# A change to a kernel

A Trainium2 kernel in Tile for eight cores. Each change is traced through the code before it is run; then its result is given, and at the end why.

## The inputs

From the reference program:

~~~python
D_MODEL = 1024
BATCH = 1
SEQ = 256
DEPTH = 2
GRID_W = 64
CTX_LEN = 256
N_MIXERS = 2
N_POOL_LAYERS = (DEPTH + 1) // 2
N_DELTA_LAYERS = DEPTH // 2
NORM_EPS = 1e-6
POOL_WINDOWS = (2, 4, 8, 16)
N_POOL_GROUPS = 4
POOL_GROUP = D_MODEL // N_POOL_GROUPS
DN_HEADS = 8
DN_HEAD_DIM = D_MODEL // DN_HEADS
DN_CONV = 5
DN_CHUNK = 64
PEER_HEADS = 8
PEER_KEY_DIM = 256
PEER_N_KEYS = 128
PEER_N_EXPERTS = PEER_N_KEYS ** 2
PEER_TOPK = 16
PEER_BLOCK = 128
kernel_name = "hybrid_pool_deltanet_peer_dit"
_drawn_inputs = setup_float32
def setup_float32(seed: int = 0) -> dict:
    key = jax.random.key(0)
    ks = jax.random.split(key, 24)
    D = D_MODEL
    f32 = jnp.float32
    nrm = lambda k, shape, s: jax.random.normal(k, shape, f32) * s
    dt = jnp.exp(jax.random.uniform(ks[13], (N_DELTA_LAYERS, 2, DN_HEADS), f32,
                                    minval=float(np.log(1e-3)), maxval=float(np.log(1e-1))))
    return {
        "x": nrm(ks[0], (BATCH, SEQ, D), 1.0),
        "c": nrm(ks[1], (BATCH, D), 1.0),
        "ctx": nrm(ks[2], (BATCH, CTX_LEN, D), 1.0),
        "c_ctx": nrm(ks[3], (D,), 1.0),
        "mod_w": nrm(ks[4], (DEPTH, D, 6 * D), 0.5 * D ** -0.5),
        "mod_b": nrm(ks[5], (DEPTH, 6 * D), 0.02),
        "norm1_g": 1.0 + nrm(ks[6], (DEPTH, D), 0.02),
        "norm2_g": 1.0 + nrm(ks[7], (DEPTH, D), 0.02),
        "pool_w": nrm(ks[8], (N_POOL_LAYERS, N_POOL_GROUPS, POOL_GROUP, POOL_GROUP), POOL_GROUP ** -0.5),
        "pool_scale": 1.0 + nrm(ks[9], (N_POOL_LAYERS, D), 0.1),
        "dn_w_in": nrm(ks[10], (N_DELTA_LAYERS, D, 4 * D + 4 * DN_HEADS), D ** -0.5),
        "dn_conv_w": nrm(ks[11], (N_DELTA_LAYERS, DN_CONV, 3 * D), DN_CONV ** -0.5),
        "dn_a_log": jnp.log(jax.random.uniform(ks[12], (N_DELTA_LAYERS, 2, DN_HEADS), f32, minval=1.0, maxval=16.0)),
        "dn_dt_bias": dt + jnp.log(-jnp.expm1(-dt)),
        "dn_norm_g": 1.0 + nrm(ks[14], (N_DELTA_LAYERS, DN_HEAD_DIM), 0.02),
        "dn_w_out": nrm(ks[15], (N_DELTA_LAYERS, D, D), D ** -0.5),
        "peer_wq": nrm(ks[16], (DEPTH, D, PEER_HEADS * PEER_KEY_DIM), D ** -0.5),
        "peer_keys": nrm(ks[17], (DEPTH, PEER_HEADS, 2, PEER_N_KEYS, PEER_KEY_DIM // 2), (PEER_KEY_DIM // 2) ** -0.5),
        "peer_u": nrm(ks[18], (DEPTH, PEER_N_EXPERTS, D), D ** -0.5),
        "peer_v": nrm(ks[19], (DEPTH, PEER_N_EXPERTS, D), 0.5),
        "final_g": 1.0 + nrm(ks[20], (D,), 0.02),
    }
def setup_float32(seed=0):
    import zlib
    import numpy as np
    out = dict(_drawn_inputs(seed))
    spreads = {}
    factors = {'ctx': 3.055,
     'c_ctx': 4.378,
     'norm1_g': 4.146,
     'norm2_g': 3.287,
     'dn_norm_g': 8.0,
     'final_g': 2.952}
    for name, (base, spread) in spreads.items():
        noise = np.random.default_rng([zlib.crc32(name.encode()), seed]).standard_normal(out[name].shape)
        drawn = base * np.exp(spread * noise) if base else spread * noise
        out[name] = __import__('jax').numpy.asarray(drawn.astype(out[name].dtype))
    for name, factor in factors.items():
        out[name] = (out[name] * factor).astype(out[name].dtype)
    return out
def setup_inputs():
    return {k: jnp.asarray(v).astype(jnp.bfloat16) for k, v in setup_float32(0).items()}
~~~

## The kernel

This version passes the check below. Parts that the changes do not touch are left out, as marked.

~~~python
import numpy as np
import ml_dtypes
import concourse.bass as bass
from concourse import mybir
BF = mybir.dt.bfloat16
F32 = mybir.dt.float32
U32 = mybir.dt.uint32
ACT = mybir.ActivationFunctionType
ALU = mybir.AluOpType
AX = mybir.AxisListType
GROUPS = [list(range(8))]
EPS = 1e-6
NEG = -1.0e30
DBG = None
GA = 4
def input_shard_spec():
    allc = ("core_a", "core_b", "hbm")
    return {
        "mod_w": (None, None, allc),
        "mod_b": (None, allc),
        "peer_wq": (None, None, allc),
        "peer_keys": (None, allc, None, None, None),
        "peer_u": (None, allc, None),
        "peer_v": (None, allc, None),
    }
def _pool_mats():
    out = np.zeros((4, 2, 256, 256), np.float64)
    for wi, w in enumerate((2, 4, 8, 16)):
        def box(n):
            m = np.zeros((n, n))
            for t in range(n):
                lo, hi = max(t - w // 2, 0), min(t - w // 2 + w, n)
                m[t, lo:hi] = 1.0 / (hi - lo)
            return m
        out[wi, 0] = np.kron(box(4), box(64)) - np.eye(256)
        out[wi, 1] = box(256) - np.eye(256)
    t = out.transpose(0, 1, 3, 2).reshape(4, 2, 2, 128, 256)
    return np.ascontiguousarray(t.transpose(3, 0, 1, 2, 4)).reshape(128, -1).astype(ml_dtypes.bfloat16)
SLOTS = [(0, 1, 16, 0), (1, 1, 8, 16), (2, 2, 5, 24), (4, 4, 3, 34), (8, 8, 1, 46)]
NSLOT = 54
def _consts_bf():
    i = np.arange(128)
    ident = np.eye(128)
    iota = np.tile(i[None], (128, 1))
# ... lines 45 to 57 left out
def _consts_f():
    i = np.arange(128)
    ident = np.eye(128)
    tri_f = (i[:, None] <= i[None]).astype(np.float64)
    tri_b = (i[:, None] >= i[None]).astype(np.float64)
    ones = np.ones((128, 128))
    return np.ascontiguousarray(np.concatenate([ident, tri_f, tri_b, ones], 1)).astype(np.float32)
def _bc(ap, dim, n):
    shape = list(ap.shape)
    v = ap.unsqueeze(dim)
    shape.insert(dim, n)
    return v.to_broadcast(shape)
def kernel(tc, ins, outs):
    nc = tc.nc
    out = outs[0]
    pid = nc.partition_id()
    def dbg(name, ap):
        if DBG is not None:
            DBG(name, ap)
    from contextlib import ExitStack
    es = ExitStack()
    const = es.enter_context(tc.sbuf_pool(name="const", bufs=1))
    wp = es.enter_context(tc.sbuf_pool(name="weights", bufs=1))
    pers = es.enter_context(tc.sbuf_pool(name="pers", bufs=1))
    work = es.enter_context(tc.sbuf_pool(name="work", bufs=2))
    ps = es.enter_context(tc.psum_pool(name="ps", bufs=4))
    accp = es.enter_context(tc.psum_pool(name="accp", bufs=1))
    def psum(name="ps"):
        return ps.tile([128, 512], F32, name=name, tag="ps")
    def psum_bf(name="psb"):
        return ps.tile([128, 1024], BF, name=name, tag="ps")
    cin = const.tile([16, 128], BF, name="cin")
    nc.sync.dma_start(out=cin[0:8, :], in_=ins["c"][0, :].rearrange("(k p) -> k p", p=128))
    nc.scalar.dma_start(out=cin[8:16, :], in_=ins["c_ctx"][:].rearrange("(k p) -> k p", p=128))
    cb_np = _consts_bf()
    cbd = nc.inline_tensor(cb_np, name="cbf")
    cb = const.tile([128, 400], BF, name="cb")
    nc.scalar.dma_start(out=cb[:], in_=cbd[:, 0:400])
    identb, iotab, onesb, sel = cb[:, 0:128], cb[:, 128:256], cb[:, 256:384], cb[:, 384:400]
    modwt = wp.tile([128, 16384], BF, name="modwt", tag="vt")
    modws = modwt[:, 0:12288].rearrange("p (l k c) -> p l k c", l=2, k=8)
    for k in range(2):
        nc.sync.dma_start(out=modws[:, 0, 4 * k:4 * k + 4], in_=ins["mod_w"][0, 512 * k:512 * k + 512].rearrange("(k p) c -> p k c", p=128))
    modb = const.tile([12, 128], BF, name="modb")
    nc.sync.dma_start(out=modb[:], in_=ins["mod_b"][:, :].rearrange("l (j c) -> (l j) c", c=128))
    xin = pers.tile([128, 4, 1024], BF, name="xin", tag="slP0")
    xs = pers.tile([128, 4, 1024], BF, name="xs", tag="slP1")
    xT = pers.tile([128, 8, 512], BF, name="xT", tag="slQ0")
    pT = pers.tile([128, 8, 512], BF, name="pT", tag="slQ1")
    pm = pers.tile([128, 4, 2, 2, 256], BF, name="pm", tag="slR0")
    sq = pers.tile([128, 8, 512], BF, name="sq", tag="slR1")
    nc.sync.dma_start(out=xin[:, 0:2, :], in_=ins["x"][0].rearrange("(a p) d -> p a d", p=128))
    nc.sync.dma_start(out=xin[:, 2:4, :], in_=ins["ctx"][0].rearrange("(a p) d -> p a d", p=128))
    grow = const.tile([48, 128], BF, name="grow")
    nc.sync.dma_start(out=grow[0:16, :], in_=ins["norm1_g"][:, :].rearrange("l (k p) -> (l k) p", p=128))
    nc.sync.dma_start(out=grow[16:32, :], in_=ins["norm2_g"][:, :].rearrange("l (k p) -> (l k) p", p=128))
    nc.sync.dma_start(out=grow[32:40, :], in_=ins["pool_scale"][0, :].rearrange("(k p) -> k p", p=128))
    nc.sync.dma_start(out=grow[40:48, :], in_=ins["final_g"][:].rearrange("(k p) -> k p", p=128))
    cf_np = _consts_f()
    cfd = nc.inline_tensor(cf_np, name="cff")
    cf = const.tile([128, cf_np.shape[1]], F32, name="cf")
    identf, trif, trib, onesf = [cf[:, i * 128:(i + 1) * 128] for i in range(4)]
    pm_np = _pool_mats()
    pmd = nc.inline_tensor(pm_np, name="poolm")
    nc.sync.dma_start(out=pm[:], in_=pmd[:, :].rearrange("p (w s k t) -> p w s k t", w=4, s=2, k=2))
    nc.sync.dma_start(out=cf[:, 0:128], in_=cfd[:, 0:128])
    poolw = pers.tile([128, 4, 2, 256], BF, name="poolw", tag="hT")
    wq, keysT, uT, vt, kraw, uraws = {}, {}, {}, {}, {}, {}
    def load_wq(l):
        wq[l] = wp.tile([128, 8, 256], BF, name=f"wq{l}", tag="wq")
        nc.sync.dma_start(out=wq[l][:], in_=ins["peer_wq"][l].rearrange("(k p) c -> p k c", p=128))
        kr = work.tile([128, 2, 128], BF, name="kraw", tag="kraw")
        nc.sync.dma_start(out=kr[:], in_=ins["peer_keys"][l, 0].rearrange("p k d -> k p d"))
        kraw[l] = kr
    def keys_T(l):
        kr = kraw[l]
        kp = psum_bf("kps")
        for p in range(2):
            nc.tensor.transpose(kp[:, p * 128:(p + 1) * 128], kr[:, p, :], identb)
        keysT[l] = wp.tile([128, 2, 128], F32, name=f"keysT{l}", tag="keysT")
        nc.vector.tensor_copy(keysT[l][:], kp[:, 0:256].rearrange("d (p k) -> d p k", p=2))
    def load_u(l, es_=range(16), on_act=lambda e: e % 2 == 1):
        if l not in uT:
            uT[l] = wp.tile([128, 8, 2048], BF, name=f"uT{l}", tag="uT")
        for e in es_:
            if (l, e) in uraws:
                raw = uraws[l, e]
            else:
                raw = work.tile([128, 1024], BF, name="uraw", tag="uraw", bufs=3)
                nc.sync.dma_start(out=raw[:], in_=ins["peer_u"][l, e * 128:(e + 1) * 128, :])
            tp = psum_bf("ups")
            for k in range(8):
                nc.tensor.transpose(tp[:, k * 128:(k + 1) * 128], raw[:, k * 128:(k + 1) * 128], identb)
            dst = uT[l][:, :, e * 128:(e + 1) * 128]
            src = tp[:].rearrange("d (k e) -> d k e", k=8)
            if on_act(e):
                nc.scalar.copy(dst, src)
            else:
                nc.vector.tensor_copy(dst, src)
    def load_v(l):
        vt[l] = wp.tile([128, 16, 1024], BF, name=f"vt{l}", tag="vt")
        for g in range(8):
            nc.sync.dma_start(out=vt[l][:, 2 * g:2 * g + 2, :],
                              in_=ins["peer_v"][l, g * 256:(g + 1) * 256, :].rearrange("(e p) d -> p e d", p=128))
    def silu_from(dst, src, shape, tag):
        e = work.tile(shape, F32, name="sl_e", tag="sl", bufs=1)
        nc.scalar.activation(e[:], src, ACT.Exp, scale=-1.0)
        nc.vector.tensor_scalar(e[:], e[:], 1.0, None, ALU.add)
        nc.vector.reciprocal(e[:], e[:])
        nc.vector.tensor_tensor(dst, src, e[:], ALU.mult)
    cps = psum_bf("cps")
    nc.tensor.transpose(cps[:, 0:16], cin[:], identb[0:16, 0:16])
    ccol = const.tile([128, 16], F32, name="ccol")
    nc.vector.tensor_copy(ccol[:], cps[:, 0:16])
    sc = const.tile([128, 2, 8], BF, name="sc")
    silu_from(sc[:].rearrange("p s k -> p (s k)"), ccol[:], [128, 16], "c")
    iota16 = const.tile([128, 128, 16], BF, name="iota16")
    nc.gpsimd.tensor_copy(iota16[:], _bc(iotab, 2, 16))
    modsT = [None, None]
    gcol = const.tile([128, 48], F32, name="gcol")
    bcol = const.tile([128, 12], F32, name="bcol")
# ... lines 179 to 181 left out
    def gain_cols():
        bps = psum_bf("bps")
        nc.tensor.transpose(bps[:, 0:12], modb[:], identb[0:12, 0:12])
        nc.vector.tensor_copy(bcol[:], bps[:, 0:12])
    def gate_bulk(t):
        nc.vector.tensor_copy(poolw[:, 0, 0, 0:1], t[:, 5, 0:1])
        nc.sync.dma_start(out=poolw[:], in_=ins["pool_w"][0].rearrange("g (k p) o -> p g k o", p=128))
    def mods(l):
        mp = psum("mps")
        for j in range(6):
            for k in range(8):
                nc.tensor.matmul(mp[:, 2 * j:2 * j + 2], modws[:, l, k, j * 128:(j + 1) * 128], sc[:, :, k], start=(k == 0), stop=(k == 7))
        if l == 0:
            gain_cols()
        mrow = const.tile([128, 6, 2], F32, name=f"mrow{l}")
        nc.vector.tensor_tensor(mrow[:], mp[:, 0:12].rearrange("p (j s) -> p j s", s=2), _bc(bcol[:, 6 * l:6 * l + 6], 2, 2), ALU.add)
        if l == 0:
            gate_bulk(mrow)
        mall = pers.tile([128, 8, 12], F32, name=f"mall{l}")
        with tc.collective(replica_groups=GROUPS, shared_outs=[mall[:]], sems=1) as cc:
            (rs,) = cc.sems
            inc = cc.remote_dma_broadcast_einops(mall[:], mrow[:].rearrange("p j s -> p (j s)"), remote_sem=rs, repeat="R p c -> S p R c")
            cc.wait_inc(rs, inc, acquire=[mall[:]])
        modsT[l] = mall[:].rearrange("p r c -> p (r c)").rearrange("p (m k s) -> p s m k", m=6, s=2)
    T = 512
    epsc = const.tile([128, 1], F32, name="epsc")
    nc.vector.memset(epsc[:], EPS)
    ss = const.tile([128, 4], F32, name="ss")
    def rsqrt_ms(dst, src, n):
        nc.scalar.activation(dst, src, ACT.Sqrt, scale=1.0 / n, bias=epsc[0:dst.shape[0], :])
        nc.vector.reciprocal(dst, dst)
    def affine_cols(l, which, gains):
        a = pers.tile([128, 2, 8], F32, name=f"aff{l}{which}")
        m = modsT[l]
        nc.vector.tensor_scalar(a[:], m[:, :, which + 1, :], 1.0, None, ALU.add)
        nc.vector.tensor_tensor(a[:], a[:], _bc(gains, 1, 2), ALU.mult)
        return a, m[:, :, which, :]
    def score_bias(l, b, ns):
        bb = pers.tile([128, ns, 8], BF, name=f"bb{l}")
# ... lines 221 to 226 left out
        qb = pers.tile([128, 2, 2], F32, name=f"qb{l}")
# ... lines 228 to 230 left out
        for st in range(ns):
            for p in range(2):
                nc.tensor.matmul(sbp[:, (st * 2 + p) * 128:(st * 2 + p + 1) * 128], qb[:, p, st:st + 1].to_broadcast([128, 128]),
                                 keysT[l][:, p, :], start=True, stop=True)
        sb = pers.tile([128, 2, 256], F32, name=f"sb{l}", tag="sb")
        nc.vector.tensor_copy(sb[:, 0:ns, :], sbp[:, 0:ns * 256].rearrange("t (s c) -> t s c", s=ns))
        yield sb
    def q_step(l, qps, hu_k, k):
        for p in range(2):
            nc.tensor.matmul(qps[p][:, 0:hu_k.shape[-1]], wq[l][:, k, p * 128:(p + 1) * 128], hu_k, start=(k == 0), stop=(k == 7))
    def finish_scores(l, ntile, qps, sqs, sb, rs_bc):
        n = ntile * 128
        qT = work.tile([128, 2, 512], F32, name="qT", tag="w4")
        nc.scalar.copy(qT[:, 0, 0:n], qps[0][:, 0:n])
        nc.vector.tensor_copy(qT[:, 1, 0:n], qps[1][:, 0:n])
        ssc = accp.tile([128, 512], F32, name="ssc", tag="acc10")
        for a in range(ntile):
            for k in range(8):
                nc.tensor.matmul(ssc[:, a:a + 1], sqs(k)[:, a * 128:(a + 1) * 128], onesb[:, 0:1], start=(k == 0), stop=(k == 7))
        rc = pers.tile([128, 4], F32, name=f"rc{l}")
        rsqrt_ms(rc[:, 0:ntile], ssc[:, 0:ntile], 1024)
        S = pers.tile([128, 4, 2, 128], F32, name="S", tag="S")
        for a2_ in range(ntile // 2):
            sp = psum("sp")
            for a in range(2):
                for p in range(2):
                    nc.tensor.matmul(sp[:, (a * 2 + p) * 128:(a * 2 + p + 1) * 128],
                                     qT[:, p, (2 * a2_ + a) * 128:(2 * a2_ + a + 1) * 128], keysT[l][:, p, :], start=True, stop=True)
            for a in range(2):
                t = 2 * a2_ + a
                nc.vector.scalar_tensor_tensor(S[:, t, :, :].rearrange("t p k -> t (p k)"), sp[:, a * 256:(a + 1) * 256], rc[:, t:t + 1],
                                               sb[:, a2_, :], ALU.mult, ALU.add)
        rbp = accp.tile([128, 512], F32, name="rbp", tag="acc11")
        for a in range(ntile):
            nc.tensor.matmul(rbp[:, a * 128:(a + 1) * 128], rc[:, a:a + 1].to_broadcast([128, 128]), identf, start=True, stop=True)
        nc.scalar.copy(rs_bc[:, 0:n], rbp[:, 0:n])
        dbg(f"S{l}", S[:, 0:ntile])
        return S
    man = tc.manual_schedule(engines={mybir.EngineType.PE, mybir.EngineType.DVE, mybir.EngineType.Activation})
    man.__enter__()
    mods(0)
    rstd0 = const.tile([128, 4], F32, name="rstd0")
    for a in (0, 2):
        nc.scalar.activation(xs[:, a, :], xin[:, a, :], ACT.Square, accum_out=ss[:, a:a + 1])
        nc.vector.scalar_tensor_tensor(xs[:, a + 1, :], xin[:, a + 1, :], 1.0, xin[:, a + 1, :], ALU.mult, ALU.mult,
                                       accum_out=ss[:, a + 1:a + 2])
    def x_transpose(k):
        tp = psum_bf("xtp")
        for a in range(4):
            nc.tensor.transpose(tp[:, a * 128:(a + 1) * 128], xin[:, a, k * 128:(k + 1) * 128], identb)
        if k < 4:
            nc.vector.tensor_copy(xT[:, k, :], tp[:, 0:512])
        else:
            nc.scalar.copy(xT[:, k, :], tp[:, 0:512])
    for k in range(4):
        x_transpose(k)
    rsqrt_ms(rstd0[:], ss[:], 1024)
    for a in range(4):
        nc.vector.tensor_scalar(xs[:, a, :], xin[:, a, :], rstd0[:, a:a + 1], None, ALU.mult)
    for k in range(4, 8):
        x_transpose(k)
    gcol_ps = psum_bf("gps")
    nc.tensor.transpose(gcol_ps[:, 0:48], grow[:], identb[0:48, 0:48])
    nc.vector.tensor_copy(gcol[:], gcol_ps[:, 0:48])
    def pool_mm(k):
        pp = accp.tile([128, 512], F32, name="pp", tag=f"acc{(k // 2) % 2}{k % 2}")
        for s in range(2):
            for kk in range(2):
                nc.tensor.matmul(pp[:, s * 256:(s + 1) * 256], xs[:, 2 * s + kk, k * 128:(k + 1) * 128],
                                 pm[:, k // 2, s, kk, :], start=(kk == 0), stop=(kk == 1))
        return pp
    pps = [pool_mm(k) for k in range(4)]
    load_wq(0)
    uextra = pers.tile([128, 2, 1024], BF, name="uextra", tag="S")
    for e in range(6):
        raw = modwt[:, 12288 + e * 1024:13312 + e * 1024] if e < 4 else uextra[:, e - 4]
        nc.sync.dma_start(out=raw, in_=ins["peer_u"][0, e * 128:(e + 1) * 128, :])
        uraws[0, e] = raw
    a1, _ = affine_cols(0, 0, g1[0])
    gt = pers.tile([128, 2, 8], F32, name="gt")
    nc.vector.tensor_tensor(gt[:], modsT[0][:, :, 2, :], _bc(pscale, 1, 2), ALU.mult)
    def pooled(k):
        for s in range(2):
            sl = slice(s * 256, (s + 1) * 256)
            if s == 0:
                nc.scalar.mul(pT[:, k, sl], pps[k][:, sl], a1[:, s, k:k + 1])
            else:
                nc.vector.tensor_scalar(pT[:, k, sl], pps[k][:, sl], a1[:, s, k:k + 1], None, ALU.mult)
        if k < 4:
            pps.append(pool_mm(k + 4))
    hx = pers.tile([128, 8, 512], F32, name="hx", tag="slX")
    hu = pers.tile([128, 8, 512], BF, name="hu", tag="slP0")
    def mix(o):
        yp = psum("yp")
        for kk in range(2):
            nc.tensor.matmul(yp[:], poolw[:, o // 2, kk, (o % 2) * 128:(o % 2 + 1) * 128], pT[:, 2 * (o // 2) + kk, :],
                             start=(kk == 0), stop=(kk == 1))
        for s in range(2):
            sl = slice(s * 256, (s + 1) * 256)
            nc.vector.scalar_tensor_tensor(hx[:, o, sl], yp[:, sl], gt[:, s, o:o + 1], xT[:, o, sl], ALU.mult, ALU.add)
        for s in range(2):
            sl = slice(s * 256, (s + 1) * 256)
            nc.scalar.mul(hu[:, o, sl], hx[:, o, sl], a2[:, s, o:o + 1])
        if o < 6:
            nc.gpsimd.tensor_tensor(sq[:, o, :], hx[:, o, :], hx[:, o, :], ALU.mult)
        else:
            nc.scalar.activation(sq[:, o, :], hx[:, o, :], ACT.Square)
    a2, b2 = affine_cols(0, 3, g2[0])
    sbg = score_bias(0, b2, 2)
    next(sbg)
    pooled(0)
    pooled(1)
    mix(0)
    pooled(2)
    pooled(3)
    mix(1)
    pooled(4)
    pooled(5)
    mix(2)
    pooled(6)
    pooled(7)
    qps = [accp.tile([128, 512], F32, name="qp", tag=f"acc0{p}") for p in range(2)]
    mix(3)
    keys_T(0)
    q_step(0, qps, hu[:, 0, :], 0)
    load_u(0, (0, 1), lambda e: e % 2 == 0)
    for o in range(4, 8):
        mix(o)
        q_step(0, qps, hu[:, o - 3, :], o - 3)
        if o == 4:
            next(sbg)
        elif o == 5:
            sb0 = next(sbg)
        load_u(0, ((2, 3), (4, 5), (6, 7), (8,))[o - 4], lambda e: e % 2 == 0)
    nc.vector.tensor_copy(modws[:, 1, 0, 0:1], hx[:, 7, 0:1])
    nc.sync.dma_start(out=modws[:, 1], in_=ins["mod_w"][1].rearrange("(k p) c -> p k c", p=128))
    for o in range(5, 8):
        q_step(0, qps, hu[:, o, :], o)
    dbg("hx", hx[:])
    rs_bc = pers.tile([128, 512], F32, name="rs_bc")
    S0 = finish_scores(0, 4, qps, lambda k: sq[:, k, :], sb0, rs_bc)
    hown = pers.tile([128, 8, 4, 16], F32, name="hown")
    nc.vector.tensor_copy(hown[:].rearrange("d k a p -> d (k a) p"),
                          hx[:].rearrange("d k (a r p) -> d (k a) r p", a=4, r=8)[:, :, bass.ds(pid, 1), :].rearrange("d q o p -> d q (o p)"))
    hT = pers.tile([128, 8, 512], BF, name="hT", tag="hT")
    for o in range(8):
        eng = nc.gpsimd if o % 2 else nc.vector
        eng.tensor_tensor(hx[:, o, :], hx[:, o, :], rs_bc[:], ALU.mult)
    for o in range(8):
        nc.scalar.activation(hT[:, o, 0:256], hx[:, o, 0:256], ACT.Identity, scale=a2[:, 0, o:o + 1], bias=b2[:, 0, o:o + 1])
        if o % 2 == 0:
            nc.vector.tensor_scalar(hT[:, o, 256:512], hx[:, o, 256:512], a2[:, 1, o:o + 1], b2[:, 1, o:o + 1], ALU.mult, ALU.add)
        else:
            nc.scalar.activation(hT[:, o, 256:512], hx[:, o, 256:512], ACT.Identity, scale=a2[:, 1, o:o + 1], bias=b2[:, 1, o:o + 1])
    dbg("hT", hT[:])
    man.__exit__(None, None, None)
    def route(l, u, ut, S):
        a0 = u * ut
        V = pers.tile([128, ut, 2, 16], F32, name="V", tag=f"V{u}")
        I = pers.tile([128, ut, 2, 16], U32, name="I", tag=f"I{u}")
        If = pers.tile([128, ut, 2, 16], F32, name="If", tag=f"If{u}")
        for a in range(ut):
            for p in range(2):
                s2 = work.tile([128, 128], F32, name="s2", tag="s2")
                src = S[:, a0 + a, p, :]
                nc.vector.max(V[:, a, p, 0:8], src)
                nc.vector.match_replace(s2[:], V[:, a, p, 0:8], src, NEG)
                nc.vector.max(V[:, a, p, 8:16], s2[:])
                nc.vector.max_index(I[:, a, p, 0:8], V[:, a, p, 0:8], src)
# ... lines 400 to 402 left out
        C = pers.tile([128, ut, NSLOT], F32, name="C", tag=f"C{u}")
        CD = pers.tile([128, ut, NSLOT], F32, name="CD", tag=f"CD{u}")
# ... lines 405 to 408 left out
        SC = pers.tile([128, ut, 16], F32, name="SC", tag=f"SC{u}")
        PO = pers.tile([128, ut, 16], U32, name="PO", tag=f"PO{u}")
        POf = pers.tile([128, ut, 16], F32, name="POf", tag=f"POf{u}")
        for a in range(ut):
            c2 = work.tile([128, NSLOT], F32, name="c2", tag="c2")
# ... lines 414 to 420 left out
        PK = pers.tile([128, ut, 3, 16], F32, name="PK", tag=f"PK{u}")
        nmx = work.tile([128, 4], F32, name="nmx", tag="nmx")
        zs = work.tile([128, 4], F32, name="zs", tag="zs")
# ... lines 424 to 426 left out
        code = work.tile([128, 4, 16], F32, name="code", tag="code")
        for a in range(ut):
            for k in range(16):
                junk = work.tile([128, NSLOT], BF, name="jk", tag="jk")
# ... lines 431 to 434 left out
        ci = work.tile([128, 2, 4, 16], U32, name="ci", tag="ci")
# ... lines 436 to 445 left out
        pks = pers.tile([48, 8, n], BF, name="pks", tag=f"pks{u}")
        nc.vector.tensor_copy(pks[:].rearrange("q s (a p) -> q s a p", p=16),
                              pkp[0:48, 0:ut * 128].rearrange("q (a s p) -> q s a p", a=ut, s=8))
        pkr = pers.tile([128, 3, n], BF, name="pkr", tag=f"pkr{u}")
# ... lines 450 to 455 left out
    def warm_sqrt(src):
        w = work.tile([128, 1], F32, name="warm", tag="warm")
        nc.vector.tensor_scalar(w[:], src, 0.0, 1.0, ALU.mult, ALU.add)
        nc.scalar.activation(w[:], w[:], ACT.Sqrt)
    def gate_matrix(l, u, ut, pkr, hot):
        n = ut * 16
        gs = pers.tile([128, 8, 16, n], BF, name="gs", tag=f"slP{u}")
        for h in range(n // 16):
            c = slice(h * 16, (h + 1) * 16)
            A, B = hot[h % 2]
# ... lines 466 to 468 left out
            for q in range(4):
                gp = psum("gp")
                for j in range(4):
                    nc.tensor.matmul(gp[:, j * 128:(j + 1) * 128], B[:, :, 4 * q + j], A[:, :, 4 * q + j], start=True, stop=True)
                q4 = h * 16 + q * 4
                nc.scalar.copy(gs[:, :, :, q4:q4 + 4].rearrange("e s f t -> e (s f) t"), gp[:].rearrange("e (t g) -> e g t", t=4))
        gr = pers.tile([128, 8, 16, n], BF, name="gr", tag=f"slR{u}")
# ... lines 476 to 481 left out
    def experts_out(l, u, ut, act, gr):
# ... lines 483 to 488 left out
        ysr = pers.tile([128, 2, ut, 1024], BF, name="ysr", tag=f"slP{u}")
        ys, yr = ysr[:, 0], ysr[:, 1]
        ac = [[accp.tile([128, 512], F32, name=f"acc{i}{j}", tag=f"acc{i if ut == 2 else u}{j}") for j in range(2)] for i in range(ut)]
        for e in range(16):
            for a in range(ut):
                for j in range(2):
                    nc.tensor.matmul(ac[a][j][:], act[:, e, a * 128:(a + 1) * 128], vt[l][:, e, j * 512:(j + 1) * 512],
                                     start=(e == 0), stop=(e == 15))
        for a in range(ut):
            nc.vector.tensor_copy(ys[:, a, 0:512], ac[a][0][:])
            nc.scalar.copy(ys[:, a, 512:1024], ac[a][1][:])
        if u == (1, 0)[l]:
            warm_sqrt(ys[:, 0, 0:1])
        with tc.collective(replica_groups=GROUPS, shared_outs=[yr], sems=1) as cc:
            (rs,) = cc.sems
            inc = cc.remote_dma_broadcast_einops(yr.rearrange("q a d -> q (a d)"), ys.rearrange("t a d -> t (a d)"),
                                                 remote_sem=rs, rearrange="R (S p) c -> S (R p) c")
            cc.wait_inc(rs, inc, acquire=[yr])
        yf = psum("yf")
        for k in range(8):
            for a in range(ut):
                nc.tensor.matmul(yf[:, k * n + a * 16:k * n + a * 16 + 16], yr[:, a, k * 128:(k + 1) * 128], sel, start=True, stop=True)
        return yf
    def peer(l, ut, S, hrhs, finish_unit, mid):
        T = 2 * ut * 128
        act = [pers.tile([128, 16, ut * 128], BF, name=f"act{u}", tag=f"slQ{u}") for u in range(2)]
        def experts_in(es_):
            for e in es_:
                if e + 3 < 16 and e + 3 >= (9, 10)[l]:
                    load_u(l, (e + 3,), lambda e: True)
                up = psum("up")
                for k in range(8):
                    nc.tensor.matmul(up[:, 0:T], uT[l][:, k, e * 128:(e + 1) * 128], hrhs(k), start=(k == 0), stop=(k == 7))
                for u in range(2):
                    nc.scalar.activation(act[u][:, e, :], up[:, u * ut * 128:(u + 1) * ut * 128], ACT.Gelu)
        pkr = []
        cuts = (0, 8, 14, 16) if l == 0 else (0, 7, 12, 16)
        for u in range(2):
            experts_in(range(cuts[u], cuts[u + 1]))
            pkr.append(route(l, u, ut, S))
        hots = pers.tile([128, 4, 128, 16], BF, name="hots", tag="slX")
        hot = [(hots[:, 2 * q], hots[:, 2 * q + 1]) for q in range(2)]
        gr = [gate_matrix(l, 0, ut, pkr[0], hot if ut == 2 else hot[0:1])]
        experts_in(range(cuts[2], 16))
        gr.append(gate_matrix(l, 1, ut, pkr[1], hot if ut == 2 else hot[1:2]))
        mid()
        if l == 0:
            for u in range(2):
                finish_unit(u, experts_out(l, u, ut, act[u], gr[u]))
        else:
            fin = finish_unit(0, experts_out(l, 0, ut, act[0], gr[0]))
            next(fin)
            yf1 = experts_out(l, 1, ut, act[1], gr[1])
            for _ in fin:
                pass
            for _ in finish_unit(1, yf1):
                pass
    mods(1)
    load_v(0)
    load_wq(1)
    nc.sync.dma_start(out=cf[:, 128:512], in_=cfd[:, 128:512])
    a11, b11 = affine_cols(1, 0, g1[1])
    a12, b12 = affine_cols(1, 3, g2[1])
    W = {}
    def dn_load():
        slRa = pers.tile([128, 4096], BF, name="slRa", tag="slR0")
        slRb = pers.tile([128, 4096], BF, name="slRb", tag="slR1")
# ... lines 556 to 560 left out
        cbm = pers.tile([128, 2048], BF, name="cbm", tag="S")
        nc.sync.dma_start(out=cbm[:], in_=cbd[:, 400:2448])
        W["lmask"] = [[cbm[:, (d * 7 + l) * 128:(d * 7 + l + 1) * 128] for l in range(7)] for d in range(2)]
        W["amask"] = [cbm[:, 1792 + d * 128:1920 + d * 128] for d in range(2)]
        for j in (1, 0, 2, 3):
            nc.sync.dma_start(out=W["W4"][:, :, j, :],
                              in_=ins["dn_w_in"][0][:, bass.ds(pid * 128 + j * 1024, 128)].rearrange("(k p) c -> p k c", p=128))
        nc.sync.dma_start(out=W["wab"], in_=ins["dn_w_in"][0][:, 4096:4128].rearrange("(k p) c -> p k c", p=128))
        cw = const.tile([15, 128], BF, name="cw")
        for j in range(3):
            nc.sync.dma_start(out=cw[j * 5:(j + 1) * 5, :], in_=ins["dn_conv_w"][0][:, bass.ds(pid * 128 + j * 1024, 128)])
        nc.vector.memset(slRb[:, 0:1560], 0.0)
        cwp = psum_bf("cwp")
        nc.tensor.transpose(cwp[:, 0:15], cw[:], identb[0:15, 0:15])
        cwc = const.tile([128, 15], F32, name="cwc")
# ... lines 576 to 578 left out
        W["hT1"] = pers.tile([128, 2, 8, 8, 32], BF, name="hT1", tag="hT")
    def finish0(u, yf):
        if u == 0:
            dn_load()
        tmpo = work.tile([128, 8, 32], F32, name="tmpo", tag="w4")
# ... lines 584 to 586 left out
        sqo = work.tile([128, 8, 32], BF, name="sqo", tag="sqo")
# ... lines 588 to 591 left out
        rs1 = pers.tile([128, 32], F32, name=f"rs1{u}")
        rsqrt_ms(rs1[:], sp1[:, 0:32], 1024)
        hn = pers.tile([128, 8, 32], BF, name=f"hn{u}")
        t1 = work.tile([128, 8, 32], F32, name="hnt", tag="w4")
# ... lines 596 to 604 left out
        if u == 0:
            slX = pers.tile([128, 2, 2048], F32, name="slXb", tag="slX")
            W["slX"] = slX
            hxs = pers.tile([128, 8, 32], F32, name="hxs")
# ... lines 609 to 614 left out
        if u == 0:
            project(0, 0)
        else:
            load_u(1, range(0, 2), lambda e: True)
            dn_alloc()
            project(0, 1)
            conv(0)
            load_u(1, range(2, 4))
            project(1, 0)
            gates()
            project(1, 1)
            conv(1)
    def project(u, part):
        def h1(k):
            return W["hT1"][:, u, :, k, :].rearrange("d r (a p) -> d a r p", a=2)
        def perm(t):
            return t.rearrange("c (a r p) -> c a r p", a=2, r=8)
        if part == 0:
# ... lines 633 to 635 left out
            abr = work.tile([32, 256], F32, name=f"abr{u}", tag="abr")
            nc.vector.tensor_copy(abr[:], abq[0:32, 0:256])
            W["abr", u] = abr
        js = (1, 0) if part == 0 else (2, 3)[:2 - u]
        pj = psum("pj")
        for x, j in enumerate(js):
# ... lines 642 to 644 left out
            if j == 3:
                zt = pers.tile([128, 256], F32, name="zt", tag="rs_bc")
                nc.vector.tensor_copy(zt[:], sl)
                W["zt"] = zt
            elif j == 0:
                nc.vector.tensor_copy(W["upad"][:, j, u, 2:258], sl)
            else:
                nc.scalar.copy(W["upad"][:, j, u, 2:258], sl)
    def dn_alloc():
        big = wp.tile([128, 16384], BF, name="dnbig", tag="vt")
        boff = [0]
        def sub(n):
            v = big[:, boff[0]:boff[0] + n]
            boff[0] += n
            return v
# ... lines 660 to 667 left out
        Aof = [pers.tile([128, 7, 4, 128], BF, name=f"Aof{d}", tag=f"slQ{d}") for d in range(2)]
        W["dn"] = [cT, sqk, kn, vn] + nine + [atn, zs, ofull, Aof]
    def gates():
        al = pers.tile([128, 2, 16], BF, name="al", tag="C1")
        nc.sync.dma_start(out=al[:, 0, :], in_=ins["dn_a_log"][:, :, :].rearrange("o d h -> o (d h)").to_broadcast([128, 16]))
        nc.sync.dma_start(out=al[:, 1, :], in_=ins["dn_dt_bias"][:, :, :].rearrange("o d h -> o (d h)").to_broadcast([128, 16]))
        alh = const.tile([128, 2, 2], F32, name="alh")
        nc.vector.tensor_copy(alh[:], al[:].rearrange("p x (d h) -> p (x d) h", h=8)[:, :, bass.ds(pid, 1)].rearrange("p (x d) o -> p x (d o)", x=2))
# ... lines 676 to 678 left out
        ab = pers.tile([128, 2, 2, 4], F32, name="ab")
# ... lines 680 to 683 left out
        abe = pers.tile([128, 18], F32, name="abe")
# ... lines 685 to 689 left out
        spl = pers.tile([128, 2, 2, 4], F32, name="spl")
        nc.vector.scalar_tensor_tensor(spl[:].rearrange("t r w a -> t (r w a)"), abf, 0.0, abe[:, 0:16], ALU.max, ALU.add)
        g = pers.tile([128, 2, 4], F32, name="g")
# ... lines 693 to 695 left out
    def conv(s):
        cT, sqk, zs = W["dn"][0], W["dn"][1], W["dn"][14]
        sl = slice(s * 256, (s + 1) * 256)
        for j in (1, 0, 2):
            if j != 0:
                cpt = psum("cp")
            cp = cpt[:, 0:256] if j != 0 else cpt[:, 256:512]
            for tap in range(5):
                nc.tensor.matmul(cp, W["dgm"][:, j * 5 + tap, :], W["upad"][:, j, s, tap:tap + 256], start=(tap == 0), stop=(tap == 4))
# ... lines 705 to 714 left out
    def token_major(s):
        cT, kn, vn = W["dn"][0], W["dn"][2], W["dn"][3]
        tp = psum_bf("kvt")
        for x in range(2):
            for a in range(2):
                t0 = (2 * s + a) * 128
                nc.tensor.transpose(tp[:, (x * 2 + a) * 128:(x * 2 + a + 1) * 128], cT[:, 1 + x, t0:t0 + 128], identb)
        nc.vector.tensor_copy(kn[:, 2 * s:2 * s + 2, :], tp[:, 0:256].rearrange("t (a d) -> t a d", a=2))
        nc.scalar.copy(vn[:, 2 * s:2 * s + 2, :], tp[:, 256:512].rearrange("t (a d) -> t a d", a=2))
    ngb = const.tile([128, 128], BF, name="ngb")
    nc.sync.dma_start(out=ngb[:], in_=ins["dn_norm_g"][:, :].to_broadcast([128, 128]))
    peer(0, 2, S0, lambda k: hT[:, k, :], finish0, lambda: None)
    slX, slRa, lmask, amask = W["slX"], W["slRa"], W["lmask"], W["amask"]
    hxr = slX[:, 0, :].rearrange("d (r k c) -> d r k c", r=8, k=8)
    wouts = []
    for q in range(2):
        w_ = pers.tile([128, 4, 1024], BF, name=f"wout{q}", tag=f"slP{q}")
        nc.sync.dma_start(out=w_[:], in_=ins["dn_w_out"][0, q * 512:(q + 1) * 512].rearrange("(k p) c -> p k c", p=128))
        wouts.append(w_)
    cT, sqk, kn, vn, kg, kbg, vb, Bm, Zm, Tm, Ym, um, wTm, atn, zs, ofull, Aof = W["dn"]
# ... lines 735 to 737 left out
    for j in range(2):
        for a in range(4):
            nc.tensor.matmul(stp[:, j * 4 + a:j * 4 + a + 1], sqk[:, j, a * 128:(a + 1) * 128], onesb[:, 0:1], start=True, stop=True)
    for d in range(2):
        nc.tensor.matmul(stp[:, 8 + d * 4:12 + d * 4], (trif, trib)[d], g[:, d, :], start=True, stop=True)
    nc.tensor.matmul(stp[:, 16:24], onesf, g[:].rearrange("t r a -> t (r a)"), start=True, stop=True)
    gcs = pers.tile([128, 2, 2, 4], F32, name="gcs")
    nc.vector.tensor_copy(gcs[:].rearrange("t x r a -> t (x r a)"), stp[:, 8:24])
    gc, gtot = gcs[:, 0], gcs[:, 1]
    lnr = pers.tile([128, 2, 4], F32, name="lnr")
# ... lines 748 to 750 left out
    rj = pers.tile([128, 2, 4], F32, name="rj")
    nc.vector.tensor_tensor(rj[:], lnk, gc, ALU.subtract)
    sx = pers.tile([128, 5, 2, 4], F32, name="sx")
    nc.vector.tensor_tensor(sx[:, 1], lnk, spl[:, :, 1, :], ALU.subtract)
    nc.vector.tensor_tensor(sx[:, 1], sx[:, 1], gc, ALU.add)
    vc = pers.tile([128, 2, 4], F32, name="vc")
# ... lines 757 to 760 left out
    kk = accp.tile([128, 512], F32, name="kk", tag="acc00")
    for a in range(4):
        c = slice(a * 128, (a + 1) * 128)
        nc.tensor.matmul(kk[:, c], kT[:, c], kT[:, c], start=True, stop=True)
    qk = accp.tile([128, 512], F32, name="qk", tag="acc01")
    for a in range(2):
        c = slice(a * 128, (a + 1) * 128)
        nc.tensor.matmul(qk[:, c], kT[:, c], qT[:, c], start=True, stop=True)
    def decay(d, cols, na):
        r2 = psum("r2")
        for a in range(na):
            nc.tensor.matmul(r2[:, a * 128:(a + 1) * 128], identb, amask[d], start=True, stop=False)
            nc.tensor.matmul(r2[:, a * 128:(a + 1) * 128], cols[:, d, a:a + 1].to_broadcast([128, 128]), identf, start=False, stop=True)
        e2 = work.tile([128, na, 128], F32, name="e2", tag="w4")
        for a in range(na):
            nc.scalar.activation(e2[:, a, :], r2[:, a * 128:(a + 1) * 128], ACT.Exp, bias=rj[:, d, a:a + 1])
        return e2
    AT = um
# ... lines 779 to 798 left out
    rq = pers.tile([128, 4], F32, name="rq")
    nc.scalar.activation(rq[:], lnr[:, 0, :], ACT.Exp)
    def fill(q):
# ... lines 802 to 814 left out
        elif q == 4:
            for d in range(2):
                for a in range(4):
                    nc.scalar.mul(kbg[:, d, a, :], kn[:, a, :], sx[:, 1, d, a:a + 1])
    v4 = lambda t: t.rearrange("j (a i) -> j a i", a=4)
    for l in range(1, 7):
        for d in range(2):
            yp = psum("yp2")
            for a in range(4):
                nc.tensor.matmul(yp[:, a * 128:(a + 1) * 128], Aof[d][:, l, a, :], Zm[:, d, a, :], start=True, stop=True)
            nc.scalar.copy(Ym[:, d], v4(yp[:]))
        for d in range(2):
            zp2 = psum("zp2")
            for a in range(4):
                nc.tensor.matmul(zp2[:, a * 128:(a + 1) * 128], Tm[:, d, a, :], Ym[:, d, a, :], start=True, stop=True)
            nc.vector.tensor_tensor(Zm[:, d], Zm[:, d], v4(zp2[:]), ALU.subtract)
            if l < 6:
                tp2 = psum("tp2")
                for a in range(4):
                    nc.tensor.matmul(tp2[:, a * 128:(a + 1) * 128], Ym[:, d, a, :], Tm[:, d, a, :], start=True, stop=True)
                nc.vector.tensor_tensor(Tm[:, d], Tm[:, d], v4(tp2[:]), ALU.subtract)
        fill(l)
    for d in range(2):
        up_ = psum("up_")
        for a in range(4):
            nc.tensor.matmul(up_[:, a * 128:(a + 1) * 128], Zm[:, d, a, :], vb[:, d, a, :], start=True, stop=True)
        nc.vector.tensor_copy(um[:, d], v4(up_[:]))
        wp_ = psum("wp_")
        for a in range(4):
            nc.tensor.matmul(wp_[:, a * 128:(a + 1) * 128], kbg[:, d, a, :], Zm[:, d, a, :], start=True, stop=True)
        nc.scalar.copy(wTm[:, d], v4(wp_[:]))
    Sf = pers.tile([128, 2, 128], F32, name="Sf")
    Sb = pers.tile([128, 2, 128], BF, name="Sb")
    vnew = pers.tile([128, 2, 128], BF, name="vnew")
    attp = [accp.tile([128, 512], F32, name=f"attp{a}", tag=f"acc{a}0") for a in range(2)]
    qsp = [accp.tile([128, 512], F32, name=f"qsp{d}", tag=f"acc{d}1") for d in range(2)]
    done = [0, 0]
    order = ((2, 3, 0, 1), (3, 2, 1, 0))
    for step in range(4):
        for d in range(2):
            a = order[d][step]
            if step == 0:
                vv = um[:, d, a, :]
            else:
                wsp = psum("wsp")
                nc.tensor.matmul(wsp[:, 0:128], wTm[:, d, a, :], Sb[:, d, :], start=True, stop=True)
                nc.vector.tensor_tensor(vnew[:, d, :], um[:, d, a, :], wsp[:, 0:128], ALU.subtract)
                vv = vnew[:, d, :]
            if a < 2:
                nc.tensor.matmul(qsp[d][:, a * 128:(a + 1) * 128], qT[:, a * 128:(a + 1) * 128], Sb[:, d, :], start=True, stop=True)
                nc.tensor.matmul(attp[a][:, 0:128], atn[:, d, a, :], vv, start=(done[a] == 0), stop=(done[a] == 1))
                done[a] += 1
            if step == 1 and d == 1:
                warm_sqrt(vnew[:, 1, 0:1])
            if step < 3:
                snp = psum("snp")
                nc.tensor.matmul(snp[:, 0:128], kg[:, d, a, :], vv, start=True, stop=True)
                if step == 0:
                    nc.vector.tensor_copy(Sb[:, d, :], snp[:, 0:128])
                    nc.scalar.copy(Sf[:, d, :], snp[:, 0:128])
                else:
                    gl = sx[:, 4, d, a:a + 1]
                    nc.vector.scalar_tensor_tensor(Sb[:, d, :], Sf[:, d, :], gl, snp[:, 0:128], ALU.mult, ALU.add)
                    nc.vector.scalar_tensor_tensor(Sf[:, d, :], Sf[:, d, :], gl, snp[:, 0:128], ALU.mult, ALU.add)
    oT = pers.tile([128, 256], BF, name="oT")
    otp = psum_bf("otp")
    oss = pers.tile([128, 2], F32, name="oss")
    for a in range(2):
        o1 = work.tile([128, 128], F32, name="o1", tag="o1")
# ... lines 884 to 888 left out
        o2 = work.tile([128, 128], F32, name="o2", tag="o2")
        nc.scalar.activation(o2[:], o1[:], ACT.Square, accum_out=oss[:, a:a + 1])
        rsqrt_ms(oss[:, a:a + 1], oss[:, a:a + 1], 128)
        ob = work.tile([128, 128], BF, name="ob", tag="ob")
# ... lines 893 to 896 left out
    keys_T(1)
    load_u(1, range(4, 10))
    with tc.collective(replica_groups=GROUPS, shared_outs=[ofull], sems=1) as cc:
        (rs,) = cc.sems
# ... lines 901 to 908 left out
    qps = [accp.tile([128, 512], F32, name="qp1", tag=f"acc0{p}") for p in range(2)]
    for m in range(8):
# ... lines 911 to 918 left out
        if m < 6:
            nc.gpsimd.tensor_tensor(sq2[:, m, :], hx2[:, m, :], hx2[:, m, :], ALU.mult)
        else:
            nc.scalar.activation(sq2[:, m, :], hx2[:, m, :], ACT.Square)
        if m > 0:
# ... lines 924 to 926 left out
    rs2 = pers.tile([128, 256], F32, name="rs2")
    S1 = finish_scores(1, 2, qps, lambda k: sq2[:, k, :], sb1, rs2)
    hown2 = pers.tile([128, 8, 2, 16], F32, name="hown2")
    nc.vector.tensor_copy(hown2[:].rearrange("d k a p -> d (k a) p"),
                          hx2.rearrange("d k (a r p) -> d (k a) r p", a=2, r=8)[:, :, bass.ds(pid, 1), :].rearrange("d q o p -> d q (o p)"))
    h2 = pers.tile([128, 8, 256], BF, name="h2", tag="hT")
    for k in range(8):
        (nc.gpsimd if k % 2 else nc.vector).tensor_tensor(hx2[:, k, :], hx2[:, k, :], rs2[:], ALU.mult)
        nc.scalar.activation(h2[:, k, :], hx2[:, k, :], ACT.Identity, scale=a12[:, 0, k:k + 1], bias=b12[:, 0, k:k + 1])
    def finish1(a, yf):
        tf = work.tile([128, 8, 16], F32, name="tf", tag="tf")
# ... lines 938 to 940 left out
        sqf = work.tile([128, 8, 16], BF, name="sqf", tag="sqf")
# ... lines 942 to 945 left out
        rsf = work.tile([128, 16], F32, name="rsf", tag="rsf")
        rsqrt_ms(rsf[:], spf[:, 0:16], 1024)
        nc.vector.tensor_tensor(tf[:], hv, _bc(rsf[:], 1, 8), ALU.mult)
        fb = work.tile([128, 8, 16], BF, name="fb", tag="fb")
# ... lines 950 to 953 left out
        fs = work.tile([16, 1024], BF, name="fs", tag="w4")
# ... lines 955 to 957 left out
        with tc.collective(replica_groups=GROUPS, shared_outs=[fr[:, a]], sems=1) as cc:
            (rs,) = cc.sems
            inc = cc.remote_dma_broadcast_einops(fr[:, a], fs[:], remote_sem=rs, repeat="R q c -> S q R c")
            cc.wait_inc(rs, inc, acquire=[fr[:, a]])
        (nc.sync, nc.scalar)[a].dma_start(out=out[0, a * 128:(a + 1) * 128, :].rearrange("(r p) d -> p r d", p=16), in_=fr[:, a])
    fr_box = []
    def alloc_fr():
        fr_box.append(wp.tile([16, 2, 8, 1024], BF, name="fr", tag="uT"))
    class _FR:
        def __getitem__(self, key):
            return fr_box[0][key]
    fr = _FR()
    peer(1, 1, S1, lambda k: h2[:, k, :], finish1, alloc_fr)
    es.close()
~~~

## The check

Each version is built for the chip and then run in the instruction-level simulator with its race detector on. The run must end, and the outputs must be finite and agree with the reference within bounds. A version can fail by a data race, a semaphore race, a deadlock, NaN or inf, wrong values, a read of memory that it has not written, or a refusal by the build. The simulator fills memory that was never written with NaN and refuses most reads of bytes that still belong to an earlier tile. Tile gives a tile its slot at its first write; tiles of one tag take their slots in the order in which the code first writes them, while other ready work may be reordered; a deadlock over slots is found when the kernel is built. The race detector takes semaphore waits and drains, with what follows from them, as order. Queue order serves between TensorE's matmuls and transposes, except in the row-tile case below; on another engine it does not order a compute instruction's write after an earlier compute instruction's read, whatever the distance. It also counts as data races, when nothing orders them, two engines on one PSUM bank and 32-partition quadrant, reads included; two matmuls from different row tiles of one tiling mode into one bank and quadrant; and two Pool instructions in which different Q7 cores both read or both write the same 16 partitions, the cores being counted from each operand's start partition. A wait on an engine's compute instruction covers its earlier compute instructions. Most reads of SBUF or PSUM bytes last written under another tensor's name are refused, padding included.

## Change 1, to the kernel above

~~~diff
--- before.py
+++ after.py
@@ -96,10 +96,6 @@
     identb, iotab, onesb, sel = cb[:, 0:128], cb[:, 128:256], cb[:, 256:384], cb[:, 384:400]
     modwt = wp.tile([128, 16384], BF, name="modwt", tag="vt")
     modws = modwt[:, 0:12288].rearrange("p (l k c) -> p l k c", l=2, k=8)
-    for k in range(2):
-        nc.sync.dma_start(out=modws[:, 0, 4 * k:4 * k + 4], in_=ins["mod_w"][0, 512 * k:512 * k + 512].rearrange("(k p) c -> p k c", p=128))
-    modb = const.tile([12, 128], BF, name="modb")
-    nc.sync.dma_start(out=modb[:], in_=ins["mod_b"][:, :].rearrange("l (j c) -> (l j) c", c=128))
     xin = pers.tile([128, 4, 1024], BF, name="xin", tag="slP0")
     xs = pers.tile([128, 4, 1024], BF, name="xs", tag="slP1")
     xT = pers.tile([128, 8, 512], BF, name="xT", tag="slQ0")
@@ -108,6 +104,10 @@
     sq = pers.tile([128, 8, 512], BF, name="sq", tag="slR1")
     nc.sync.dma_start(out=xin[:, 0:2, :], in_=ins["x"][0].rearrange("(a p) d -> p a d", p=128))
     nc.sync.dma_start(out=xin[:, 2:4, :], in_=ins["ctx"][0].rearrange("(a p) d -> p a d", p=128))
+    for k in range(2):
+        nc.sync.dma_start(out=modws[:, 0, 4 * k:4 * k + 4], in_=ins["mod_w"][0, 512 * k:512 * k + 512].rearrange("(k p) c -> p k c", p=128))
+    modb = const.tile([12, 128], BF, name="modb")
+    nc.sync.dma_start(out=modb[:], in_=ins["mod_b"][:, :].rearrange("l (j c) -> (l j) c", c=128))
     grow = const.tile([48, 128], BF, name="grow")
     nc.sync.dma_start(out=grow[0:16, :], in_=ins["norm1_g"][:, :].rearrange("l (k p) -> (l k) p", p=128))
     nc.sync.dma_start(out=grow[16:32, :], in_=ins["norm2_g"][:, :].rearrange("l (k p) -> (l k) p", p=128))
@@ -119,7 +119,8 @@
     identf, trif, trib, onesf = [cf[:, i * 128:(i + 1) * 128] for i in range(4)]
     pm_np = _pool_mats()
     pmd = nc.inline_tensor(pm_np, name="poolm")
-    nc.sync.dma_start(out=pm[:], in_=pmd[:, :].rearrange("p (w s k t) -> p w s k t", w=4, s=2, k=2))
+    for w in range(4):
+        nc.sync.dma_start(out=pm[:, w], in_=pmd[:, w * 1024:(w + 1) * 1024].rearrange("p (s k t) -> p s k t", s=2, k=2))
     nc.sync.dma_start(out=cf[:, 0:128], in_=cfd[:, 0:128])
     poolw = pers.tile([128, 4, 2, 256], BF, name="poolw", tag="hT")
     wq, keysT, uT, vt, kraw, uraws = {}, {}, {}, {}, {}, {}
@@ -268,7 +269,6 @@
         return S
     man = tc.manual_schedule(engines={mybir.EngineType.PE, mybir.EngineType.DVE, mybir.EngineType.Activation})
     man.__enter__()
-    mods(0)
     rstd0 = const.tile([128, 4], F32, name="rstd0")
     for a in (0, 2):
         nc.scalar.activation(xs[:, a, :], xin[:, a, :], ACT.Square, accum_out=ss[:, a:a + 1])
@@ -289,6 +289,7 @@
         nc.vector.tensor_scalar(xs[:, a, :], xin[:, a, :], rstd0[:, a:a + 1], None, ALU.mult)
     for k in range(4, 8):
         x_transpose(k)
+    mods(0)
     gcol_ps = psum_bf("gps")
     nc.tensor.transpose(gcol_ps[:, 0:48], grow[:], identb[0:48, 0:48])
     nc.vector.tensor_copy(gcol[:], gcol_ps[:, 0:48])
@@ -301,9 +302,8 @@
         return pp
     pps = [pool_mm(k) for k in range(4)]
     load_wq(0)
-    uextra = pers.tile([128, 2, 1024], BF, name="uextra", tag="S")
-    for e in range(6):
-        raw = modwt[:, 12288 + e * 1024:13312 + e * 1024] if e < 4 else uextra[:, e - 4]
+    for e in range(4):
+        raw = modwt[:, 12288 + e * 1024:13312 + e * 1024]
         nc.sync.dma_start(out=raw, in_=ins["peer_u"][0, e * 128:(e + 1) * 128, :])
         uraws[0, e] = raw
     a1, _ = affine_cols(0, 0, g1[0])
@@ -353,7 +353,6 @@
     mix(3)
     keys_T(0)
     q_step(0, qps, hu[:, 0, :], 0)
-    load_u(0, (0, 1), lambda e: e % 2 == 0)
     for o in range(4, 8):
         mix(o)
         q_step(0, qps, hu[:, o - 3, :], o - 3)
@@ -361,14 +360,15 @@
             next(sbg)
         elif o == 5:
             sb0 = next(sbg)
-        load_u(0, ((2, 3), (4, 5), (6, 7), (8,))[o - 4], lambda e: e % 2 == 0)
     nc.vector.tensor_copy(modws[:, 1, 0, 0:1], hx[:, 7, 0:1])
     nc.sync.dma_start(out=modws[:, 1], in_=ins["mod_w"][1].rearrange("(k p) c -> p k c", p=128))
     for o in range(5, 8):
         q_step(0, qps, hu[:, o, :], o)
+    load_u(0, (0,), lambda e: True)
     dbg("hx", hx[:])
     rs_bc = pers.tile([128, 512], F32, name="rs_bc")
     S0 = finish_scores(0, 4, qps, lambda k: sq[:, k, :], sb0, rs_bc)
+    load_u(0, (1, 2, 3), lambda e: True)
     hown = pers.tile([128, 8, 4, 16], F32, name="hown")
     nc.vector.tensor_copy(hown[:].rearrange("d k a p -> d (k a) p"),
                           hx[:].rearrange("d k (a r p) -> d (k a) r p", a=4, r=8)[:, :, bass.ds(pid, 1), :].rearrange("d q o p -> d q (o p)"))
@@ -514,7 +514,7 @@
         act = [pers.tile([128, 16, ut * 128], BF, name=f"act{u}", tag=f"slQ{u}") for u in range(2)]
         def experts_in(es_):
             for e in es_:
-                if e + 3 < 16 and e + 3 >= (9, 10)[l]:
+                if e + 3 < 16 and e + 3 >= (4, 10)[l]:
                     load_u(l, (e + 3,), lambda e: True)
                 up = psum("up")
                 for k in range(8):
~~~

### Trace

1. Hunks in order.
   - Loads: the two `mod_w` DMAs and `modb` move below the `x`/`ctx` loads (`modwt` tag `vt`, `modb` in `const`).
   - `pm`: one DMA becomes four, one per `w`.
   - `mods(0)` moves from the head of the manual region to after `x_transpose(7)` (PSUM tag `ps`, `mrow0`, `mall0`, `poolw`).
   - `uextra` (tag `S`) goes; preloaded `raw` tiles drop from 6 to 4, all in `modwt[:, 12288:16384]`.
   - `load_u` calls for experts 0..8 inside the `mix` loop go; expert 0 is loaded after the last `q_step`, experts 1..3 after `finish_scores`, all with ACT copies.
   - The `experts_in` threshold for `l = 0` drops from 9 to 4.

2. Moved loads. `modws` is a view of `modwt`, made before the move and still defined above the loop. The destination is `modws[:, 0, 4k:4k+4]`, with source rows 512k..512k+511 rearranged to `p k c`: [128, 4, 768], because the sharded width is 6144/8 = 768 and 2*8*768 = 12288. `xin` takes `slP0` with no earlier tenant. Does any reader of `modb` or `modws` sit above the new place? The readers are in `mods` and `gain_cols`, called much later. Closed.

3. Split of `pm`. A row of `pmd` is ordered w, s, k, t, with 2*2*256 = 1024 columns per `w`. Trip 0 takes columns 0..1023, trip 1 takes 1024..2047, trip 3 takes 3072..4095. Destination `pm[:, w]` is [128, 2, 2, 256], the same as the source after `p (s k t) -> p s k t`. Together they cover all 4096 elements. `pool_mm(k)` reads `pm[:, k // 2, s, kk, :]`: k=0 reads w=0, k=7 reads w=3. Each range is written under the name `pm` before use. The partition axis stays dim 0, as the Trainium skill's SBUF page requires of an operand.

4. `mods(0)` later. Does anything between the old and new places need its results? The block between reads `xin`, `ss`, `epsc`, `identb` and writes `xs`, `ss`, `xT`, `rstd0`; none comes from `mods`. The first reader of `modsT[0]` is `affine_cols(0, 0, g1[0])`, after `load_wq(0)`, still after the call. `bcol` is written inside the call by `gain_cols`, before the `mrow` add. `gate_bulk(mrow)` writes `poolw[:, 0, 0, 0:1]` and then DMAs over the whole tile; the first reader is `mix(0)`. `gcol` is filled just after; lines 179 to 181 are left out, but `gcol` itself is declared above.

5. Can the new queue order on PE, DVE and ACT form a cycle? Under `manual_schedule` these run in code order. Squares on ACT and DVE need only `xin`. `x_transpose(0..7)` takes eight `ps` tiles over four slots: the tile for k=4 needs the slot of k=0, freed by the DVE copy of k=0, which precedes it. The copies for k=4..7 are on ACT, behind the Sqrt, which needs `ss` from earlier instructions. Then `mps` (slot of k=4), `bps` (slot of k=5) and `gps` (slot of k=6) come; all wait on ACT copies already queued ahead and dependent only on PE transposes ahead. `mp` is read by the `mrow` add after the `bcol` copy; `bps` is a different slot, so nothing waits on `mp` to be freed first. No back edge.

6. On the sync queue, the `poolw` DMA waits for the DVE write from `mrow`, which waits for `mod_w` and `modb`, both earlier in that queue's code order. `pm`, `cf[:, 0:128]` and the `x` loads also stand above. `load_wq(0)` and the four `peer_u` DMAs come below and feed nothing that `mrow` needs. No cycle there either.

7. The collective. `mall0` has its own tag and no earlier tenant, so a remote write cannot hit an older tile's bytes. The block keeps `sems=1` and `cc.wait_inc(rs, inc, acquire=[mall[:]])`, and every core runs the same order. The semaphore lines are unaltered.

8. Removal of `uextra`. Does another line name it? Only `raw = ... uextra[:, e - 4]`, also removed. Tag `S` keeps `S` (4*2*128*4 = 4096 bytes) and `cbm` (2048*2 = 4096 bytes), so the slot size stays. `S` is now first written in `finish_scores` with no earlier tenant. SBUF does not grow.

9. Raw ranges: e=0 covers 12288..13311, e=3 covers 15360..16383, which is the end of `modwt`. The refill `modws[:, 1]` covers elements 6144..12287, disjoint from them. `load_v(0)` writes the next `vt` tenant after `mods(1)`, and all transposes of the four raws come earlier in code, so the release that depends on all accessors covers them.

10. Is each expert column of `uT0` written once before its matmul? Before `peer`: 0, then 1, 2, 3. In `experts_in`: e=0 gives e+3 = 3 < 4, no load; e=1 loads 4; e=7 loads 10; e=8 (second range) loads 11; e=12 loads 15; e=13 fails `e + 3 < 16`. So 4..15 load once each, three trips before use. `(0, e)` is in `uraws` only for 0..3; the rest take `uraw`, 3 slots, DMA then eight transposes then the ACT copy. For l=1 the threshold 10 is kept, with 0..1, 2..3 and 4..9 loaded elsewhere. No hole.

11. `load_u(0, (0,), ...)` first writes `uT0`, tag `uT`, with no tenant before it. `nc.scalar.copy(dst, src)` reads PSUM and writes bf16 to SBUF, legal for ACT. The `ups` tiles use the rotating `ps` tag. `qps` sits in `acc00`/`acc01`, other banks, so the transposes between the last `q_step` and the `qT` copies do not clear its bits. Loads of 1..3 follow `S0`; `rbp` is in `acc11`.

12. Was a removed `load_u` a needed ordering step for `sbg`? The generator is advanced at o=4 and o=5 as before, after `keys_T(0)`; removing the `ups` tiles between adds no wait for a `ps` slot to `sbg`. Some of `score_bias` is left out; its printed matmuls read `keysT` and `qb` only.

13. In `experts_in` the extra `ups` tiles for 4..8 alternate with `up`. Each is freed by an ACT instruction dependent on PE work earlier in code, the pattern that 9..15 already had, and `uraw` slots free at the transposes. No slot waits on a later write.

14. No fault was found. The riskiest new access is the read of `uT[l][:, k, e * 128:(e + 1) * 128]` for experts 4..8, now filled late; it is closed by `e + 3 >= (4, 10)[l]` with the loads of 0 and (1, 2, 3). Next is the later `mods(0)`, closed by its first reader `affine_cols` standing below it. The forecast is a pass.

Verdict before the run: it passes the check (chance of passing: 93 in 100).

### Result

The version passed the check.

## Why change 1 passed

A near version deadlocked:

~~~text
concourse.bass_interp.DeadlockException: Deadlock detected!
Tile uraw_818 (needed by I-819, InstDMACopy from kernel.py::148) is waiting for a slot of tag 'uraw' (without tag= or offset=, a tile's tag is its name) of pool 'work' (bufs=3); all of that tag's slots are held by uraw_749, uraw_772, uraw_795.
Tile S_537 (needed by I-543, InstTensorScalarPtr from kernel.py::262) is waiting for a slot of tag 'S' (without tag= or offset=, a tile's tag is its name) of pool 'pers' (bufs=1); all of that tag's slots are held by uextra_316.
If the tiles on a line above must be live at the same time, raise bufs= for their tag or give some of them another tag.
[cut]
~~~

From that version to this one:

~~~diff
--- before.py
+++ after.py
@@ -303,7 +303,6 @@
     pps = [pool_mm(k) for k in range(4)]
     load_wq(0)
-    uextra = pers.tile([128, 2, 1024], BF, name="uextra", tag="S")
-    for e in range(6):
-        raw = modwt[:, 12288 + e * 1024:13312 + e * 1024] if e < 4 else uextra[:, e - 4]
+    for e in range(4):
+        raw = modwt[:, 12288 + e * 1024:13312 + e * 1024]
         nc.sync.dma_start(out=raw, in_=ins["peer_u"][0, e * 128:(e + 1) * 128, :])
         uraws[0, e] = raw
~~~

The weakest place was tag `S`. Delaying `load_u` moves the transposes of experts 4 and 5 from the `mix` loop, before `finish_scores`, into `experts_in`, after it. In the original kernel the removed tuple `(4, 5)` let `uextra` finish before `S` was written.

The near version kept `uextra` while its readers had moved. Its message says `S_537` waits for the one `S` slot, held by `uextra_316`. That slot is freed only after the transposes of experts 4 and 5. The rest of the circle is likely this: expert 4's `ups` tile follows the `up` tile of `e=0` in tag `ps`; that `up` needs `hT`; `hT` needs `hx` times `rs_bc`, whose DVE multiplies stand after the `S` write. The `uraw` line fits: the three held slots would be experts 6, 7 and 8, with expert 9 waiting.

This version stops at `for e in range(4)`, so no `uextra` exists. `S` meets a free slot, and experts 4 to 15 use `uraw`. Experts 0 to 3 lie in `modwt[:, 12288:16384]`, and their transposes all precede `load_v(0)`, which takes `vt`.

The rule, from the message and from the way Tile releases a tile: with one slot per tag, a later tile waits at its first write until every access of the earlier tile is done. The near version yields no program, so nothing reaches a chip; this version has not been run on a chip.

The trace in hindsight. Step 8 decided it: `uextra` has no other reader and "`S` is now first written in `finish_scores` with no earlier tenant". Steps 9 and 10 complete it: experts 0 to 3 leave `modwt` before `load_v(0)`, and experts 4 to 15 load once each. The trace did not say that keeping `uextra` would deadlock, and step 14 ranked other places as riskiest. One detail of step 1 is false, without effect on the verdict: the removed call for experts 0 and 1 stood before the `mix` loop `for o in range(4, 8)`, and only the calls for experts 2 to 8 stood inside it. The pass settles the queue-order question of step 5 and the PSUM question of step 13. Step 12 rested partly on the left-out lines of `score_bias`, and step 4 on those after `bcol`.

To carry over. When a change delays the reads of a preloaded tile, check whether another tile of its single-slot tag is now first written before those reads, and whether the reads in turn wait on that tile's work.
